# A change to a kernel

A Trainium2 kernel in raw Bass. Each change is traced through the code before it is run; then its result is given, and at the end why.

## The inputs

From the reference program:

~~~python
D_MODEL = 2048
BATCH = 1
SEQ = 256
DEPTH = 1
CONV_CH = 1024
CONV_K = 31
N_HEADS = 8
QK_NOPE = 128
QK_ROPE = 64
V_HEAD = 128
QK_HEAD = QK_NOPE + QK_ROPE
Q_LORA = 768
KV_LORA = 512
ATTN_CH = N_HEADS * V_HEAD
MIX_WIDTH = CONV_CH + ATTN_CH
IN_COLS = 2 * CONV_CH + Q_LORA + KV_LORA + QK_ROPE
ROPE_THETA = 10000.0
Q_BLOCK = 128
D_FF = ((8 * D_MODEL // 3 + 255) // 256) * 256
EPS = 1e-6
POOL_WIDTH = D_MODEL // 2
POOL_WINDOWS = (2, 4, 8, 16)
POOL_GROUP = POOL_WIDTH // len(POOL_WINDOWS)
LRU_WIDTH = D_MODEL // 2
LRU_HEADS = 8
LRU_HEAD_DIM = LRU_WIDTH // LRU_HEADS
CONV_WIDTH = 4
LRU_C = 8.0
MIX_WIDTH_2 = POOL_WIDTH + LRU_WIDTH
IN_PROJ_WIDTH = POOL_WIDTH + 2 * LRU_WIDTH
PEER_HEADS = 8
PEER_N_KEYS = 128
PEER_N_EXPERTS = PEER_N_KEYS * PEER_N_KEYS
PEER_D_KEY = 256
PEER_HALF = PEER_D_KEY // 2
PEER_TOPK = 16
PEER_CHUNK = 128
_drawn_inputs = setup_inputs
def setup_inputs(seed=0):
    out = dict(first_inputs(seed))
    for name, value in second_inputs(seed + 1).items():
        if name != "x":
            out[name + "_2"] = value
    return out
def setup_inputs(seed=0):
    import zlib
    import numpy as np
    out = dict(_drawn_inputs(seed))
    spreads = {}
    factors = {'conv_ln_b': 3.154,
     'norm1_g_2': 3.928,
     'pool_b_2': 7.617,
     'pool_scale_2': 18.987,
     'conv_b_2': 12.506,
     'gate_a_b_2': 64.0,
     'gate_x_b_2': 50.406,
     'norm2_g_2': 30.272,
     'norm_f_g_2': 7.851}
    for name, (base, spread) in spreads.items():
        noise = np.random.default_rng([zlib.crc32(name.encode()), seed]).standard_normal(out[name].shape)
        drawn = base * np.exp(spread * noise) if base else spread * noise
        out[name] = __import__('jax').numpy.asarray(drawn.astype(out[name].dtype))
    for name, factor in factors.items():
        out[name] = (out[name] * factor).astype(out[name].dtype)
    return out
~~~

## The kernel

This version passes the check below. Parts that the changes do not touch are left out, as marked.

~~~python
from contextlib import ExitStack
import numpy as np
import concourse.bass as bass
from concourse import mybir
ALU = mybir.AluOpType
ACT = mybir.ActivationFunctionType
AX = mybir.AxisListType
F32 = mybir.dt.float32
F32R = mybir.dt.float32r
I32 = mybir.dt.int32
U32 = mybir.dt.uint32
P = 128
S = 256
TT = S // P
D = 2048
DT = D // P
# ... lines 17 to 30 left out
POOL_WINDOWS = (2, 4, 8, 16)
WMAX = max(POOL_WINDOWS)
LRU_C = 8.0
LCONV = 4
PH = 8
NKEY = 128
# ... lines 37 to 44 stand in the diff
CG = 256
HCH = 16
CHUNKS = [(c, min(HCH, FT - c)) for c in range(0, FT, HCH)]
def unit_plan():
    seq = [("in1", 26, True), ("kraw", 1, False), ("uq", HEADS, False), ("ukv", HEADS // 2, False), ("out1", 16, True)]
    for j, (_, n) in enumerate(CHUNKS):
# ... lines 51 to 57 left out
        for _ in range(n):
# ... lines 59 to 66 left out
UNIT0, PIECE0, PLAIN0, FREE, LOADS = unit_plan()
NORMS = (("q", QLT), ("kv", KVT), ("ln", CT), ("conv", CT), ("attn", 8), ("post", 16),
         ("ffn", 16), ("postf", 16), ("n1", 16), ("n2", 16))
NI = {name: n for n, (name, _) in enumerate(NORMS)}
# ... lines 71 to 82 left out
def param_columns():
    at, col = {}, 0
# ... lines 85 to 89 left out
def build(nc, A, out):
    PC, NPARAM = param_columns()
    n_param_dmas = sum(len(t) for t in PARAM_TILES)
    with ExitStack() as ctx:
        def sem(name):
            return ctx.enter_context(nc.semaphore(name))
        base = -(-nc.sbuf_base // 64) * 64
# ... lines 97 to 103 stand in the diff
            return nc.alloc_sbuf_tensor_at(name, shape, dt, offset=place[region] + 4 * start)
        raw = sb("raw", "raw", 0, [P, RING, UNIT])
        whi = sb("whi", "whi", 0, [P, 4, KU, P], F32R)
        wlo = sb("wlo", "wlo", 0, [P, 4, KU, P], F32R)
        xhi = sb("xhi", "xhi", 0, [P, DT, S], F32R)
        xlo = sb("xlo", "xlo", 0, [P, DT, S], F32R)
        res = sb("res", "res", 0, [P, DT, S])
        tmp = sb("tmp", "tmp", 0, [P, DT, S])
        mix = sb("mix", "mix", 0, [P, DT, S])
        r_at = [0]
        def keep(name, shape, dt=F32):
            n = int(np.prod(shape[1:]))
            t = sb(name, "rest", r_at[0], shape, dt)
            r_at[0] += -(-n // 8) * 8
            assert r_at[0] <= 4736
            return t
        par = keep("par", [P, NPARAM])
        ident = keep("ident", [P, P])
        ones = keep("ones", [P, P])
        rotT = keep("rotT", [P, P])
        freq_row = keep("freq_row", [1, P])
        mask = keep("mask", [P, 3, P])
        meansq = keep("meansq", [P, S])
        invms = keep("invms", [P, S])
        rstd = keep("rstd", [P, S])
        small = keep("small", [P, 64])
# ... lines 130 to 137 stand in the diff
        sq_sum = keep("sq_sum", [P, 2, S])
        sq_r = keep("sq_r", [P, 2, 2, S])
        CPAD = CONV_K - 1
        prow = sb("prow", "tmp", 0, [P, len(PARAM_TILES), P])
        xin = sb("xin", "mix", 0, [P, TT, D])
        xn = sb("xn", "arena", 0, [P, TT, D])
        xsq = sb("xsq", "xlo", 0, [P, TT, D])
# ... lines 145 to 165 left out
        l_x = sb("l_x", "arena", 2176, [P, 8, LPAD + S])
        l_i = sb("l_i", "arena", 2176, [P, 8, S])
        l_gelu = sb("l_gelu", "arena", 4248, [P, 8, S])
        l_xc = sb("l_xc", "arena", 6296, [P, 8, S])
        win = sb("win", "arena", 8344, [P, WMAX + S])
        win2 = sb("win2", "arena", 8616, [P, WMAX + S])
        edge = sb("edge", "arena", 8888, [P, len(POOL_WINDOWS), WMAX])
# ... lines 173 to 199 stand in the diff
        pos_in = sem("pos_in")
        slot_full = [sem(f"slot_full{n}") for n in range(RING)]
        w_hi = sem("w_hi")
        w_lo = sem("w_lo")
        piece_used = sem("piece_used")
        plain_used = sem("plain_used")
# ... lines 206 to 221 left out
        norm_inv = sem("norm_inv")
# ... lines 223 to 253 left out
        zgain_in = sem("zgain_in")
        rstd_T = sem("rstd_T")
        rstd_tok = sem("rstd_tok")
# ... lines 257 to 279 left out
        tok_T = sem("tok_T")
        tok_r = sem("tok_r")
        key_T = sem("key_T")
        key_ready = sem("key_ready")
        wq_ready = sem("wq_ready")
        sc_done = sem("sc_done")
        sc_ready = sem("sc_ready")
        sel_max = sem("sel_max")
# ... lines 288 to 299 stand in the diff
        fin_out = sem("fin_out")
        stored = sem("stored")
        dve_step = sem("dve_step")
        const_step = sem("const_step")
        def landed(unit):
# ... lines 305 to 323 left out
        def in2_unit(g):
            name, first = ("in2a", 0) if g < 8 else ("in2b", 8) if g < 11 else ("in2c", 11)
# ... lines 326 to 328 left out
        def _(sp):
            for t in range(TT):
                sp.dma_start(xin[:, t, :], A["x"][0, t * P:(t + 1) * P, :]).then_inc(x_in[t], 16)
            def slot_free(unit, i=None, step=0):
# ... lines 333 to 336 left out
                if i is None:
                    sp.wait_ge(s, count)
                else:
                    sp.wait_ge(s, i * step + (count - step))
# ... lines 341 to 345 left out
            def group(unit, w, cols):
                for half in range(2):
                    slot_free(unit + half)
                    split_unit(unit + half, block_of(w, half * KU, KU, cols))
            def groups(unit, n, parts, halves_first=False):
                for m in range(4):
                    j, half = (m % 2, m // 2) if halves_first else (m // 2, m % 2)
                    w, cols, step, k0, k = parts[j]
# ... lines 354 to 384 left out
            for a in range(2):
                sp.dma_start(plain(u, DT, 2, ROPE)[:, :, a, :], block_of(A["w_in"], 0, DT, c, ROPE))\
                    .then_inc(slot_full[u % RING], 16)
            for m in range(HEADS):
# ... lines 389 to 391 left out
                for a in range(2):
                    for at, c, m in ((a * NOPE, 0, NOPE), (2 * NOPE + a * ROPE, NOPE, ROPE)):
                        src = block_of(A["w_uq"], half * QLT // 2, QLT // 2, (2 * n + a) * QK + c, m)
                        sp.dma_start(w[:, :, at:at + m], src).then_inc(slot_full[u % RING], 16)
            for n in range(HEADS // 2):
# ... lines 397 to 399 left out
                sp.dma_start(plain(u, KVT, c), block_of(A["w_ukv"], 0, KVT, n * c, c)).then_inc(slot_full[u % RING], 16)
# ... lines 401 to 410 left out
            for n, w in enumerate(("gate_a_w_2", "gate_x_w_2")):
                u = UNIT0["gates"] + n
                slot_free(u)
                sp.dma_start(plain(u, 8, P), A[w][0].rearrange("h p c -> p h c")).then_inc(slot_full[u % RING], 16)
            for n in range(8, 12):
                if n == 11:
                    u = UNIT0["pool"]
                    slot_free(u)
                    sp.dma_start(plain(u, 4, 2, 2 * P), A["pool_w_2"][0].rearrange("g (k p) c -> p g k c", p=P))\
                        .then_inc(slot_full[u % RING], 16)
                group(in2_unit(n), A["w_in_2"], IN2_COLS[n])
            groups(UNIT0["out2"], 4, [(A["w_out_2"], j * CG, 2 * CG, 0, KU) for j in range(2)])
            for n, w in enumerate(("peer_keys1_2", "peer_keys2_2")):
                u = UNIT0["keys"] + n
# ... lines 425 to 440 stand in the diff
            steps = [0]
            def link(ins):
                steps[0] += 1
                ins.then_inc(const_step, 1)
                pool.wait_ge(const_step, steps[0])
# ... lines 446 to 466 left out
            nc.gpsimd.memset(halfpi[:], float(np.pi / 2)).then_inc(const_ready, 1)
# ... lines 468 to 470 left out
            for m, name in enumerate(WIDE):
# ... lines 472 to 477 left out
                nc.gpsimd.tensor_tensor(sq_sum[:], a, b, ALU.add).then_inc(sq_added, 1)
                pool.wait_ge(sq_added, 7 * m + 1)
                with pool.Fori(1, 4) as i:
                    for j in range(2):
                        pool.wait_ge(norm_sq, i * 2 + (n + j + 1))
                        pool.sem_inc(pool_step, 1)
                        a = sq_r[:, j] if sq is None else two_tiles(sq, j, i)
                        nc.gpsimd.tensor_tensor(sq_sum[:], sq_sum[:], a, ALU.add).then_inc(sq_added, 1)
                        pool.wait_ge(sq_added, i * 2 + (7 * m + j))
                        pool.sem_inc(pool_step, 1)
                if name in POOL_LO:
                    u, n = UNIT0[POOL_LO[name]], PIECE0[POOL_LO[name]]
                    for q in range(4):
                        w = raw[:, (u + q // 2) % RING, 0:KU * CG].rearrange("p (k f c) -> p k f c", k=KU, f=2)
# ... lines 492 to 513 stand in the diff
            pe.wait_ge(const_ready, 2)
            def x_tiles(src, t, f4, bank):
                for f in range(4):
                    c = (f4 * 4 + f) * P
                    last = nc.tensor.transpose(bank[:, f * P:(f + 1) * P], src[:, t, c:c + P], ident[:])
                return last
            for n in range(8):
                t, f4 = n // 4, n % 4
# ... lines 522 to 524 left out
                x_tiles(xin, t, f4, pg[n % 3]).then_inc(x_T, 1)
# ... lines 526 to 531 left out
            for n in range(8):
                t, f4 = n // 4, n % 4
# ... lines 534 to 536 left out
                x_tiles(xn, t, f4, pl[1 + n % 3]).then_inc(xn_T, 1)
            def norm_total(n, sq):
                tiles = NORMS[n][1]
                if n:
                    pe.wait_ge(norm_inv, n)
# ... lines 542 to 546 left out
            def wide_total(name):
                n = NI[name]
                pe.wait_ge(norm_inv, n)
                pe.wait_ge(sq_added, 7 * (WIDE.index(name) + 1))
                mm(pnorm, ones[:], sq_sum[:, 0, :], start=True, stop=False)
                mm(pnorm, ones[:], sq_sum[:, 1, :], start=False, stop=True).then_inc(norm_sum, 1)
# ... lines 553 to 567 left out
            def group(piece, banks, rest=None, **k):
                half_group(piece, 0, banks, **k)
                if rest:
                    pe.wait_ge(*rest)
                half_group(piece + 2, 1, banks, **k)
            PAIRS = (pl[0:2], pl[2:4])
# ... lines 574 to 659 left out
            for hd in range(HEADS):
# ... lines 661 to 674 left out
                mm(pg[1 + hd % 2][:, P:S], v_tok[:, 1, v], probT[:, b + S:b + S + P], start=False, stop=True,
                   skip_group_check=True).then_inc(o_done, 1)
# ... lines 677 to 723 left out
            pe.sem_inc(plain_used, 2)
# ... lines 725 to 728 left out
            pe.wait_ge(slot_full[u % RING], landed(u))
# ... lines 730 to 741 left out
            pe.sem_inc(plain_used, 1)
# ... lines 743 to 749 left out
            for n in range(4):
                u = UNIT0["keys"] + n // 2
                pe.wait_ge(slot_full[u % RING], landed(u))
                if n == 3:
                    pe.wait_ge(key_ready, 1)
                for f in range(4):
                    last = nc.tensor.transpose(pg[n % 3][:, f * P:(f + 1) * P], plain(u, PH, P)[:, n % 2 * 4 + f, :], ident[:])
                last.then_inc(key_T, 1)
            pe.wait_ge(key_T, 4)
# ... lines 759 to 799 stand in the diff
            def copy(o, i):
                return nc.scalar.activation(o, i, ACT.Copy)
            def four(bank):
                return bank[:].rearrange("p (a b) -> p a b", a=4)
            def two(bank):
                return bank[:].rearrange("p (a b) -> p a b", a=2)
            def norm_squares(n, src, sq):
                tiles = NORMS[n][1]
                for t in range(0, tiles, 4):
                    e = min(t + 4, tiles)
                    activation(sq[:, t:e, :], src[:, t:e, :], ACT.Square).then_inc(norm_sq, 1)
            def norm_root(n):
                act.wait_ge(norm_inv, n + 1)
                if n:
                    act.wait_ge(norm_out, tiles_before(n))
                activation(rstd[:], invms[:], ACT.Sqrt).then_inc(norm_rstd, 1)
            def weights_hi(unit, piece, k=KU, i=None, step=0, halves=(0, 1)):
                for half in halves:
                    u = unit + half
                    act.wait_ge(slot_full[u % RING], landed(u) if i is None else i * (2 * step) + landed(u))
                    w = raw[:, u % RING, 0:k * CG].rearrange("p (k f c) -> p k f c", k=k, f=2)
                    for f in range(2):
                        n = piece + 2 * half + f
                        if n >= 4:
                            act.wait_ge(piece_used, n - 3 if i is None else i * step + (n - 3))
                        copy(whi[:, n % 4, 0:k, :], w[:, :, f, :]).then_inc(w_hi, 1)
            def input_hi(ready, gain):
                for t4 in range(0, DT, 4):
# ... lines 828 to 831 left out
                    for t in (t4, t4 + 2):
                        activation(tmp[:, t:t + 2, :], res[:, t:t + 2, :], ACT.Square).then_inc(norm_sq, 1)
            for t in range(TT):
                act.wait_ge(x_in[t], 16)
                activation(xsq[:, t, :], xin[:, t, :], ACT.Square, accum_out=x_stat[:, t:t + 1]).then_inc(x_sq, 1)
                for f4 in range(4):
                    n = 4 * t + f4
                    act.wait_ge(x_T, n + 1)
                    copy(res[:, f4 * 4:f4 * 4 + 4, t * P:(t + 1) * P], four(pg[n % 3])).then_inc(res_ready, 1)
# ... lines 841 to 866 left out
            PAIRS = (pl[0:2], pl[2:4])
# ... lines 868 to 911 left out
            def exponentials(hd):
# ... lines 913 to 917 left out
                activation(prob[:, b:b + P], score[:, b:b + P], ACT.Exp, bias=small[:, m:m + 1],
                           accum_out=small[:, m + 2:m + 3]).then_inc(exp_ready, 1)
                activation(prob[:, b + P:b + 3 * P], score[:, b + P:b + 3 * P], ACT.Exp, bias=small[:, m + 1:m + 2],
                           accum_out=small[:, m + 3:m + 4]).then_inc(exp_ready, 1)
# ... lines 922 to 950 left out
            def layer(name, turns, ready, dst, sq):
                u, n = UNIT0[name], PIECE0[name]
                def out(g, i=None):
                    done = n + 6 if g == 0 and i is None else n + 4 * (g + 1)
# ... lines 955 to 1039 left out
            for hd in range(8):
                activation(l_r[:, hd, :], l_r[:, hd, :], ACT.Exp, scale=small[:, 8 + hd:9 + hd]).then_inc(decay, 1)
# ... lines 1042 to 1049 left out
            act.wait_ge(piece_used, PIECE0["out2"])
            for t in range(0, DT, 4):
                act.wait_ge(*((pool_y, t + 4) if t < 8 else (lru_y, t - 4)))
                copy(xhi[:, t:t + 4, :], mix[:, t:t + 4, :]).then_inc(x_hi, 1)
# ... lines 1054 to 1056 left out
            def query_input(g, i=None):
                act.wait_ge(z_scaled, g + 1 if i is None else i * 2 + (g + 1))
                copy(two_tiles(zhi, g, i), two_tiles(mix, g, i)).then_inc(z_hi, 1)
                if g >= 2 or i is not None:
                    k = 7 * WIDE.index("n2") + g - 2
                    act.wait_ge(sq_added, max(k, 7 * WIDE.index("n2") + 1) if i is None else i * 2 + k)
                activation(sq_r[:, g % 2], two_tiles(res, g, i), ACT.Square).then_inc(norm_sq, 1)
# ... lines 1064 to 1073 left out
                query_input(0, i)
            weights_hi(UNIT0["wq"], PIECE0["wq"])
            query_input(7)
            for n in range(4):
                act.wait_ge(key_T, n + 1)
                copy(keysT[:, 4 * n:4 * n + 4, :], four(pg[n % 3])).then_inc(key_ready, 1)
# ... lines 1080 to 1114 stand in the diff
        def _(dve):
            V = nc.vector
            steps = [0]
            def link(ins):
                steps[0] += 1
                ins.then_inc(dve_step, 1)
                dve.wait_ge(dve_step, steps[0])
            def norm_inverse(n, d):
# ... lines 1123 to 1126 left out
                V.reciprocal(invms[:], meansq[:]).then_inc(norm_inv, 1)
# ... lines 1128 to 1135 left out
            def weights_lo(unit, piece, k=KU, i=None, step=0, between=None, halves=(0, 1)):
                for half in halves:
                    u = unit + half
                    w = raw[:, u % RING, 0:k * CG].rearrange("p (k f c) -> p k f c", k=k, f=2)
                    for f in range(2):
                        n = piece + 2 * half + f
                        dve.wait_ge(w_hi, n + 1 if i is None else i * step + (n + 1))
                        V.tensor_tensor(wlo[:, n % 4, 0:k, :], w[:, :, f, :], whi[:, n % 4, 0:k, :].bitcast(F32), ALU.subtract)\
                            .then_inc(w_lo, 1)
                        if between:
                            between()
# ... lines 1147 to 1158 left out
            c_ = cosT[:]
# ... lines 1160 to 1171 left out
            for n in range(8):
                t, f4 = n // 4, n % 4
# ... lines 1174 to 1307 left out
            for c, (t0, n) in enumerate(CHUNKS):
                u, pc = UNIT0[f"gu{c}"], PIECE0[f"gu{c}"]
                def scale_gates(i=None):
                    k = pairs + 1
                    done = pc + 6 if i is None and c == 0 else pc + 4
# ... lines 1313 to 1350 left out
                def down_out(g, i=None):
                    dve.wait_ge(piece_used, pd + 4 * (g + 1) if i is None else i * 8 + (pd + 4 * (g + 1)))
                    for f in range(2):
                        t = 2 * g + f
                        d = tmp[:, t, :] if i is None else tmp[:, bass.ds(i * 4 + t, 1), :].rearrange("p a b -> p (a b)")
                        bank = pl[2 * (g % 2) + f][:, 0:S]
# ... lines 1357 to 1420 left out
            def pool_group(g):
                w = POOL_WINDOWS[g]
                dve.wait_ge(in2_ready, 2 + 4 + g + 1)
                for f in (2 * g, 2 * g + 1):
                    cur, other, spare, step = p_u[:, f, :], win[:], win2[:], 1
                    while step < w:
                        link(V.tensor_tensor(other[:, step:], cur[:, step:], cur[:, 0:WMAX + S - step], ALU.add))
                        cur, other, spare, step = other, spare, other, 2 * step
# ... lines 1429 to 1475 left out
            def out2_out(g, i=None):
# ... lines 1477 to 1482 left out
                dve.wait_ge(out2_ready, 2 + g + 1 if i is None else i * 2 + (2 + g + 1))
# ... lines 1484 to 1487 left out
            def query_input(g, i=None):
                dve.wait_ge(z_hi, g + 1 if i is None else i * 2 + (g + 1))
# ... lines 1490 to 1505 left out
            def wide(ap, axis, shape):
                return ap.unsqueeze(axis).broadcast_to(shape)
            def best(sets):
                for s, rest, v, ix in sets:
                    last = V.max(v[:, 0:8], s)
                link(last)
                for s, rest, v, ix in sets:
                    V.max_index(ix[:, 0:8], v[:, 0:8], s)
                    last = V.match_replace(rest, v[:, 0:8], s, NEG)
                link(last)
                for s, rest, v, ix in sets:
                    last = V.max(v[:, 8:16], rest)
                link(last)
# ... lines 1519 to 1616 stand in the diff
                dve.sem_inc(fin_inv, 1)
# ... lines 1618 to 1625 stand in the diff
        'conv_b_2', 'gate_a_w_2', 'gate_a_b_2', 'gate_x_w_2', 'gate_x_b_2', 'lru_lambda_2', 'w_out_2', 'norm2_g_2',
        'peer_wq_2', 'peer_keys1_2', 'peer_keys2_2', 'peer_u_2', 'peer_v_2', 'norm_f_g_2']
def kernel(**inputs):
    import concourse.bacc as bacc
    from concourse.bass_utils import run_bass_kernel_spmd
# ... lines 1631 to 1640 left out
~~~

## The check

Each version is built for the chip and then run in the instruction-level simulator with its race detector on. The run must end, and the outputs must be finite and agree with the reference within bounds. A version can fail by a data race, a semaphore race, a deadlock, NaN or inf, wrong values, a read of memory that it has not written, or a refusal by the build. The simulator fills memory that was never written with NaN and refuses most reads of bytes that still belong to an earlier tile.

## Change 1, to the kernel above

~~~diff
--- before.py
+++ after.py
@@ -37,8 +37,31 @@
 TOPK = 16
 HSLOTS = TT * TOPK
 SLOTS = PH * HSLOTS
-GR = 4
 NEG = -3.0e38
+HROWS = PH * TOPK
+def row_order():
+    order = [("u", 0, n, k) for n in range(PH) for k in range(TOPK)]
+    for n in range(PH):
+        for k in range(TOPK):
+            order += [("u", 1, n, k), ("v", 0, n, k)]
+    return order + [("v", 1, n, k) for n in range(PH) for k in range(TOPK)]
+ROW_ORDER = row_order()
+ROW_AT = {what: j for j, what in enumerate(ROW_ORDER)}
+ROWS_FIRST = 5
+ROWS_ALL = 17
+ROWS_GROW = 64
+def row_buffers():
+    before, uses, plan = {}, {}, []
+    ring = list(range(ROWS_FIRST))
+    for j in range(len(ROW_ORDER)):
+        if j == ROWS_GROW:
+            ring = list(range(ROWS_FIRST, ROWS_ALL)) + ring[j % ROWS_FIRST:] + ring[:j % ROWS_FIRST]
+        b = ring[j % ROWS_FIRST if j < ROWS_GROW else (j - ROWS_GROW) % ROWS_ALL]
+        uses[b] = uses.get(b, 0) + 1
+        plan.append((b, uses[b], before.get(b, 0)))
+        before[b] = j + 1
+    return plan
+ROW_PLAN = row_buffers()
 RING = 4
 UNIT = 2048
 KU = 8
@@ -97,7 +120,7 @@
         place = {}
         at = base
         for name, words in (("raw", RING * UNIT), ("whi", 4 * 1024), ("wlo", 4 * 1024), ("xhi", DT * S), ("xlo", DT * S),
-                            ("res", DT * S), ("tmp", DT * S), ("mix", DT * S), ("arena", 10240), ("rest", 4736)):
+                            ("res", DT * S), ("tmp", DT * S), ("mix", DT * S), ("arena", 10240), ("rest", 4736), ("spare", 960)):
             place[name] = at
             at += words * 4
         def sb(name, region, start, shape, dt=F32):
@@ -130,8 +153,6 @@
         x_stat = keep("x_stat", [P, 6])
         halfpi = keep("halfpi", [P, 1])
         iota16 = keep("iota16", [P, TOPK])
-        idx_r = keep("idx_r", [P, GR], I32)
-        w_r = keep("w_r", [P, HSLOTS])
         gate = keep("gate", [P, SLOTS])
         expert = keep("expert", [P, SLOTS], I32)
         dots = keep("dots", [P, SLOTS])
@@ -173,27 +194,32 @@
         p_d = tmp[:, 0:8, :]
         l_m = tmp[:, 8:16, :]
         l_r = mix[:, 8:16, :]
-        zc = sb("zc", "arena", 0, [P, TT, D])
-        acc = sb("acc", "arena", TT * D, [P, TT, D])
-        keysT = sb("keysT", "arena", 2 * TT * D, [P, 2 * PH, NKEY])
+        acc = sb("acc", "arena", 0, [P, TT, D])
+        keysT = sb("keysT", "arena", TT * D, [P, 2 * PH, NKEY])
+        gain_d = sb("gain_d", "arena", TT * D + 2 * PH * NKEY, [P, D])
         zhi = sb("zhi", "tmp", 0, [P, DT, S], F32R)
         zlo = sb("zlo", "mix", 0, [P, DT, S], F32R)
-        row = [sb(f"row{n}", ("res", "xlo")[n // 2], n % 2 * D, [P, D]) for n in range(GR)]
-        qh = sb("qh", "xhi", 0, [P, 2, 2, S])
-        sc = sb("sc", "xhi", 1024, [P, 2, 4, NKEY])
-        work = sb("work", "xhi", 2048, [P, 4, NKEY])
-        cand = sb("cand", "xhi", 2560, [P, TT, TOPK * TOPK])
-        cand2 = sb("cand2", "xhi", 3072, [P, TT, TOPK * TOPK])
-        top_v = sb("top_v", "xhi", 3584, [P, 4, TOPK])
-        top_i = sb("top_i", "xhi", 3648, [P, 4, TOPK], U32)
-        top_f = sb("top_f", "xhi", 3712, [P, 4, TOPK])
-        ctop = sb("ctop", "xhi", 3776, [P, TT, TOPK])
-        cpos = sb("cpos", "xhi", 3808, [P, TT, TOPK], U32)
-        cposi = sb("cposi", "xhi", 3840, [P, 2, TT, TOPK], I32)
-        cposf = sb("cposf", "xhi", 3904, [P, 2, TT, TOPK])
-        gain_f = sb("gain_f", "raw", 0, [P, D])
-        pl = [ctx.enter_context(nc.psum_tensor(f"pl{n}", [P, 512], F32)) for n in range(4)]
-        pg = [ctx.enter_context(nc.psum_tensor(f"pg{n}", [P, 512], F32)) for n in range(4)]
+        homes = [("xlo", 0), ("xlo", D), ("arena", 10240 - D), ("res", 0), ("res", D)]
+        homes += [("raw", n * UNIT) for n in range(RING)]
+        homes += [(region, n * D) for region in ("whi", "wlo", "tmp", "mix") for n in range(2)]
+        row = [sb(f"row{n}", region, start, [P, D]) for n, (region, start) in enumerate(homes)]
+        qh = sq_r
+        sc = [sb(f"sc{t}", "xhi", t * 2 * PH * NKEY, [P, PH, 2, NKEY]) for t in range(TT)]
+        work = sb("work", "spare", 0, [P, 2, NKEY])
+        cand = sb("cand", "spare", 256, [P, TOPK * TOPK])
+        cand2 = sb("cand2", "spare", 512, [P, TOPK * TOPK])
+        top_v = sb("top_v", "spare", 768, [P, 2, TOPK])
+        top_i = sb("top_i", "spare", 800, [P, 2, TOPK], U32)
+        top_f = sb("top_f", "spare", 832, [P, 2, TOPK])
+        ctop = sb("ctop", "spare", 864, [P, TOPK])
+        cpos = sb("cpos", "spare", 880, [P, TOPK], U32)
+        cposi = sb("cposi", "spare", 896, [P, 2, TOPK], I32)
+        cposf = sb("cposf", "spare", 928, [P, 2, TOPK])
+        pl_all = ctx.enter_context(nc.psum_tensor("pl", [P, 2048], F32))
+        pg_all = ctx.enter_context(nc.psum_tensor("pg", [P, 2048], F32))
+        pl = [pl_all[:, n * 512:(n + 1) * 512] for n in range(4)]
+        pg = [pg_all[:, n * 512:(n + 1) * 512] for n in range(4)]
+        z_at = (pg_all, pl_all)
         pnorm = pg[3][:, 0:S]
         x_in = [sem(f"x_in{t}") for t in range(TT)]
         par_in = sem("par_in")
@@ -288,12 +314,12 @@
         sel_exp = sem("sel_exp")
         sel_ready = sem("sel_ready")
         gain_in = sem("gain_in")
-        idx_copied = sem("idx_copied")
         pool_step = sem("pool_step")
-        row_full = [sem(f"row_full{n}") for n in range(GR)]
+        row_full = [sem(f"row_full{n}") for n in range(ROWS_ALL)]
         row_used = sem("row_used")
         act_ready = sem("act_ready")
-        w_copied = sem("w_copied")
+        weight_ready = sem("weight_ready")
+        z_ready = sem("z_ready")
         fin_sq = sem("fin_sq")
         fin_inv = sem("fin_inv")
         fin_rstd = sem("fin_rstd")
@@ -425,16 +451,15 @@
                 slot_free(u)
                 sp.dma_start(plain(u, PH, P), A[w][0].rearrange("h p c -> p h c")).then_inc(slot_full[u % RING], 16)
             sp.wait_ge(lru_y, 8)
-            for t in range(TT):
-                sp.dma_start(zc[:, t, :], A["norm2_g_2"].broadcast_to([P, D])).then_inc(zgain_in, 16)
+            sp.dma_start(gain_d[:], A["norm2_g_2"].broadcast_to([P, D])).then_inc(zgain_in, 16)
             groups(UNIT0["wq"], 4, [(A["peer_wq_2"], j * CG, 2 * CG, 0, KU) for j in range(2)])
-            sp.wait_ge(w_lo, FREE[-1][1])
-            sp.dma_start(gain_f[:], A["norm_f_g_2"].rearrange("(a n) -> a n", a=1).broadcast_to([P, D])).then_inc(gain_in, 16)
+            sp.wait_ge(z_ready, TT)
+            sp.dma_start(gain_d[:], A["norm_f_g_2"].rearrange("(a n) -> a n", a=1).broadcast_to([P, D])).then_inc(gain_in, 16)
             for t in range(TT):
                 for half in range(2):
                     c = slice(half * D // 2, (half + 1) * D // 2)
                     sp.wait_ge(fin_out, 2 * t + half + 1)
-                    sp.dma_start(out[0, t * P:(t + 1) * P, c], zc[:, t, c]).then_inc(stored, 16)
+                    sp.dma_start(out[0, t * P:(t + 1) * P, c], acc[:, t, c]).then_inc(stored, 16)
             sp.wait_ge(stored, 2 * 16 * TT)
         @block.gpsimd
         def _(pool):
@@ -492,22 +517,20 @@
                         pool.wait_ge(w_hi, n + q + 1)
                         nc.gpsimd.tensor_tensor(wlo[:, (n + q) % 4], w[:, :, q % 2, :], whi[:, (n + q) % 4].bitcast(F32),
                                                 ALU.subtract).then_inc(w_lo, 1)
-            for n, table in enumerate(("peer_u_2", "peer_v_2")):
-                with pool.Fori(0, PH) as hd:
-                    for j in range(HSLOTS):
-                        done = n * SLOTS + j
-                        if n == 0 and j % TOPK == 0:
-                            pool.wait_ge(sel_ready, hd * TT + (j // TOPK + 1))
-                            pool.sem_inc(pool_step, 1)
-                        pool.wait_ge(row_used, hd * HSLOTS + (done + 1))
-                        pool.sem_inc(pool_step, 1)
-                        nc.gpsimd.tensor_copy(idx_r[:, j % GR:j % GR + 1], expert[:, bass.ds(hd * HSLOTS + j, 1)])\
-                            .then_inc(idx_copied, 1)
-                        pool.wait_ge(idx_copied, hd * HSLOTS + (done + 1))
-                        pool.sem_inc(pool_step, 1)
-                        nc.gpsimd.indirect_dma_start(row[j % GR][:], None, A[table][0],
-                                                     bass.IndirectOffsetOnAxis(ap=idx_r[:, j % GR:j % GR + 1], axis=0))\
-                            .then_inc(row_full[j % GR], 16)
+            for j, (table, t, n, k) in enumerate(ROW_ORDER):
+                b, _, used = ROW_PLAN[j]
+                if table == "u" and k == 0:
+                    pool.wait_ge(sel_ready, t * PH + n + 1)
+                if j == 3:
+                    pool.wait_ge(tok_r, 8)
+                if j == ROWS_GROW:
+                    pool.wait_ge(sc_ready, 2 * PH)
+                if used:
+                    pool.wait_ge(row_used, used)
+                at = t * HROWS + n * TOPK + k
+                nc.gpsimd.indirect_dma_start(row[b][:], None, A["peer_u_2" if table == "u" else "peer_v_2"][0],
+                                             bass.IndirectOffsetOnAxis(ap=expert[:, at:at + 1], axis=0))\
+                    .then_inc(row_full[b], 16)
         @block.tensor
         def _(pe):
             mm = nc.tensor.matmul
@@ -759,41 +782,59 @@
             pe.sem_inc(plain_used, 2)
             wide_total("n2")
             pe.wait_ge(z_lo, 8)
-            def peer_scores(j, i=None):
-                pe.wait_ge(wq_ready, j + 3 if i is None else i * 2 + (j + 3))
-                if i is not None:
-                    pe.wait_ge(sc_ready, i * 2 + (j - 1))
+            def queries(n):
+                bank, first = pl[n % 2], PIECE0["wq"] + 4 * n
+                pe.wait_ge(wq_ready, n + 1)
+                for half in range(2):
+                    for f in range(2):
+                        m = first + 2 * half + f
+                        q = bank[:, f * S:(f + 1) * S]
+                        pe.wait_ge(w_hi, m + 1)
+                        for t in range(KU):
+                            x = half * KU + t
+                            mm(q, whi[:, m % 4, t, :], zhi[:, x, :], start=(half == 0 and f == 0 and t == 0), stop=False,
+                               skip_group_check=True)
+                            mm(q, whi[:, m % 4, t, :], zlo[:, x, :], start=False, stop=False, skip_group_check=True)
+                        pe.wait_ge(w_lo, m + 1)
+                        for t in range(KU):
+                            last = mm(q, wlo[:, m % 4, t, :], zhi[:, half * KU + t, :], start=False,
+                                      stop=(half == 1 and t == KU - 1), skip_group_check=True)
+                        last.then_inc(piece_used, 1)
+            def peer_scores(n):
+                pe.wait_ge(wq_ready, n + 3)
+                if n >= 2:
+                    pe.wait_ge(sc_ready, 2 * (n - 1))
                 for m in range(4):
                     t, half = m // 2, m % 2
-                    n = half * PH + j
-                    keys = keysT[:, n, :] if i is None else keysT[:, bass.ds(i * 2 + n, 1), :].rearrange("p a b -> p (a b)")
-                    last = mm(pg[j][:, m * P:(m + 1) * P], qh[:, j, half, t * P:(t + 1) * P], keys, start=True, stop=True)
+                    last = mm(pl[2 + n % 2][:, m * P:(m + 1) * P], qh[:, n % 2, half, t * P:(t + 1) * P], keysT[:, half * PH + n, :],
+                              start=True, stop=True)
                 last.then_inc(sc_done, 1)
-            pe.wait_ge(wq_ready, 1)
-            group(PIECE0["wq"], PAIRS[0], xh=zhi, xl=zlo)
+            queries(0)
             pe.wait_ge(key_ready, 4)
             peer_scores(0)
             for t in range(TT):
-                last = nc.tensor.transpose(pl[2][:, t * P:(t + 1) * P], rstd[:, t * P:(t + 1) * P], ident[:])
+                last = nc.tensor.transpose(pl[3][:, t * P:(t + 1) * P], rstd[:, t * P:(t + 1) * P], ident[:])
             last.then_inc(rstd_T, 1)
+            pe.wait_ge(norm_inv, NI["n2"] + 1)
             for m in range(8):
                 t, f4 = m // 4, m % 4
-                if m >= 2:
+                if m == 4:
+                    pe.wait_ge(rstd_tok, 1)
+                elif m == 5:
+                    pe.wait_ge(sc_ready, 2)
+                elif m >= 6:
                     pe.wait_ge(tok_r, m - 1)
+                bank = pg[f4] if t == 0 else pl[3 - m % 2]
                 for f in range(4):
-                    last = nc.tensor.transpose(pg[1 + m % 2][:, f * P:(f + 1) * P],
+                    last = nc.tensor.transpose(bank[:, f * P:(f + 1) * P],
                                                res[:, f4 * 4 + f, t * P:(t + 1) * P], ident[:])
                 last.then_inc(tok_T, 1)
-            pe.wait_ge(rstd_tok, 1)
-            pe.wait_ge(wq_ready, 2)
-            group(PIECE0["wq"] + 4, PAIRS[1], xh=zhi, xl=zlo)
+            queries(1)
             pe.wait_ge(tok_r, 8)
             peer_scores(1)
-            with pe.Fori(1, PH // 2) as i:
-                for j in range(2):
-                    pe.wait_ge(wq_ready, i * 2 + (j + 1))
-                    group(PIECE0["wq"] + 4 * j, PAIRS[j], xh=zhi, xl=zlo, i=i, step=8)
-                    peer_scores(j, i)
+            for n in range(2, PH):
+                queries(n)
+                peer_scores(n)
         @block.scalar
         def _(act):
             activation = nc.scalar.activation
@@ -1080,35 +1121,45 @@
             norm_root(NI["n2"])
             def score_copy(n):
                 act.wait_ge(sc_done, n + 1)
-                if n >= 2:
-                    act.wait_ge(sel_max, TT * (n - 1))
-                copy(sc[:, n % 2], four(pg[n % 2])).then_inc(sc_ready, 1)
-            def gate_exp(n):
-                act.wait_ge(sel_max, TT * (n + 1))
-                g = gate[:, n * HSLOTS:(n + 1) * HSLOTS]
+                bank = four(pl[2 + n % 2])
+                for t in range(TT):
+                    copy(sc[t][:, n], bank[:, 2 * t:2 * t + 2]).then_inc(sc_ready, 1)
+            def gate_exp(t, n):
+                act.wait_ge(sel_max, t * PH + n + 1)
+                at = t * HROWS + n * TOPK
+                g = gate[:, at:at + TOPK]
                 activation(g, g, ACT.Exp).then_inc(sel_exp, 1)
+            def gelu_dots(t, half):
+                act.wait_ge(row_used, ROW_AT["u", t, half * 4 + 3, TOPK - 1] + 1)
+                at = t * HROWS + half * 4 * TOPK
+                d = dots[:, at:at + 4 * TOPK]
+                activation(d, d, ACT.Gelu_apprx_tanh).then_inc(act_ready, 1)
             weights_hi(UNIT0["wq"] + 2, PIECE0["wq"] + 4)
             score_copy(0)
             act.wait_ge(rstd_T, 1)
-            copy(small[:, 56:56 + TT], pl[2][:, 0:TT * P].rearrange("p (t c) -> p t c", t=TT)[:, :, 0]).then_inc(rstd_tok, 1)
-            for n in range(8):
-                act.wait_ge(tok_T, n + 1)
-                t, f4 = n // 4, n % 4
-                copy(acc[:, t, f4 * 512:(f4 + 1) * 512], pg[1 + n % 2][:]).then_inc(tok_r, 1)
-            for n in range(1, PH + 2):
+            copy(small[:, 56:56 + TT], pl[3][:, 0:TT * P].rearrange("p (t c) -> p t c", t=TT)[:, :, 0]).then_inc(rstd_tok, 1)
+            for m in range(8):
+                act.wait_ge(tok_T, m + 1)
+                t, f4 = m // 4, m % 4
+                copy(acc[:, t, f4 * 512:(f4 + 1) * 512], pg[f4] if t == 0 else pl[3 - m % 2]).then_inc(tok_r, 1)
+            for n in range(1, PH):
                 if n + 1 < PH:
                     weights_hi(UNIT0["wq"] + 2 * (n + 1), PIECE0["wq"] + 4 * (n + 1))
-                if n < PH:
-                    score_copy(n)
-                if n >= 2:
-                    gate_exp(n - 2)
+                score_copy(n)
             for n in range(PH):
-                act.wait_ge(row_used, GR + (n + 1) * HSLOTS)
-                d = dots[:, n * HSLOTS:(n + 1) * HSLOTS]
-                activation(d, d, ACT.Gelu_apprx_tanh).then_inc(act_ready, 1)
+                gate_exp(0, n)
+                if n == 5:
+                    gelu_dots(0, 0)
+            gate_exp(1, 0)
+            gelu_dots(0, 1)
+            for n in range(1, PH):
+                gate_exp(1, n)
+                if n == 5:
+                    gelu_dots(1, 0)
+            gelu_dots(1, 1)
             for t in range(TT):
-                act.wait_ge(row_used, GR + 2 * SLOTS - (TT - 1 - t) * TOPK)
-                activation(zc[:, t, :], acc[:, t, :], ACT.Square, accum_out=small[:, 32 + t:33 + t]).then_inc(fin_sq, 1)
+                act.wait_ge(row_used, ROW_AT["v", t, PH - 1, TOPK - 1] + 1)
+                activation(acc[:, t, :], z_at[t][:], ACT.Square, accum_out=small[:, 32 + t:33 + t]).then_inc(fin_sq, 1)
                 act.wait_ge(fin_inv, t + 1)
                 activation(small[:, 36 + t:37 + t], small[:, 34 + t:35 + t], ACT.Sqrt).then_inc(fin_rstd, 1)
         @block.vector
@@ -1519,98 +1570,76 @@
                 for s, rest, v, ix in sets:
                     last = V.max_index(ix[:, 8:16], v[:, 8:16], rest)
                 link(last)
-            def best_keys(n, t):
-                dve.wait_ge(sc_ready, n + 1)
-                best([(sc[:, n % 2, m, :], work[:, m, :], top_v[:, m, :], top_i[:, m, :]) for m in (2 * t, 2 * t + 1)])
-                V.tensor_copy(top_f[:, 2 * t:2 * t + 2, :], top_i[:, 2 * t:2 * t + 2, :])
-                link(V.tensor_tensor(cand[:, t, :].rearrange("p (a b) -> p a b", a=TOPK),
-                                     wide(top_v[:, 2 * t, :], 2, [P, TOPK, TOPK]),
-                                     wide(top_v[:, 2 * t + 1, :], 1, [P, TOPK, TOPK]), ALU.add))
-            def choose(n, t):
-                best([(cand[:, t, :], cand2[:, t, :], ctop[:, t, :], cpos[:, t, :])])
-                ci = cpos[:, t, :].bitcast(I32)
-                V.tensor_scalar(cposi[:, 0, t, :], ci, 4, None, ALU.logical_shift_right)
-                link(V.tensor_scalar(cposi[:, 1, t, :], ci, 15, None, ALU.bitwise_and))
-                at = n * HSLOTS + t * TOPK
-                V.tensor_tensor(gate[:, at:at + TOPK], ctop[:, t, :], ctop[:, t, 0:1].broadcast_to([P, TOPK]), ALU.subtract)\
+            def best_keys(t, n):
+                dve.wait_ge(sc_ready, 2 * n + t + 1)
+                best([(sc[t][:, n, m, :], work[:, m, :], top_v[:, m, :], top_i[:, m, :]) for m in range(2)])
+                V.tensor_copy(top_f[:], top_i[:])
+                link(V.tensor_tensor(cand[:].rearrange("p (a b) -> p a b", a=TOPK),
+                                     wide(top_v[:, 0, :], 2, [P, TOPK, TOPK]),
+                                     wide(top_v[:, 1, :], 1, [P, TOPK, TOPK]), ALU.add))
+            def choose(t, n):
+                best([(cand[:], cand2[:], ctop[:], cpos[:])])
+                ci = cpos[:].bitcast(I32)
+                V.tensor_scalar(cposi[:, 0, :], ci, 4, None, ALU.logical_shift_right)
+                link(V.tensor_scalar(cposi[:, 1, :], ci, 15, None, ALU.bitwise_and))
+                at = t * HROWS + n * TOPK
+                V.tensor_tensor(gate[:, at:at + TOPK], ctop[:], ctop[:, 0:1].broadcast_to([P, TOPK]), ALU.subtract)\
                     .then_inc(sel_max, 1)
-                link(V.tensor_copy(cposf[:, :, t, :], cposi[:, :, t, :]))
+                link(V.tensor_copy(cposf[:], cposi[:]))
                 full = [P, TOPK, TOPK]
                 j16 = iota16[:].unsqueeze(1).broadcast_to(full)
-                picks = [c_[:, t, :].rearrange("p (k j) -> p k j", k=TOPK) for c_ in (cand, cand2)]
+                picks = [c_[:].rearrange("p (k j) -> p k j", k=TOPK) for c_ in (cand, cand2)]
                 for half in range(2):
-                    last = V.tensor_tensor(picks[half], wide(cposf[:, half, t, :], 2, full), j16, ALU.is_equal)
+                    last = V.tensor_tensor(picks[half], wide(cposf[:, half, :], 2, full), j16, ALU.is_equal)
                 link(last)
                 for half in range(2):
-                    last = V.tensor_tensor(picks[half], picks[half], wide(top_f[:, 2 * t + half, :], 1, full), ALU.mult)
+                    last = V.tensor_tensor(picks[half], picks[half], wide(top_f[:, half, :], 1, full), ALU.mult)
                 link(last)
                 for half in range(2):
-                    last = V.tensor_reduce(cposf[:, half, t, :], picks[half], AX.X, ALU.add)
+                    last = V.tensor_reduce(cposf[:, half, :], picks[half], AX.X, ALU.add)
                 link(last)
-                V.scalar_tensor_tensor(expert[:, at:at + TOPK], cposf[:, 0, t, :], float(NKEY), cposf[:, 1, t, :],
+                V.scalar_tensor_tensor(expert[:, at:at + TOPK], cposf[:, 0, :], float(NKEY), cposf[:, 1, :],
                                        ALU.mult, ALU.add).then_inc(sel_ready, 1)
-                dve.wait_ge(sel_ready, n * TT + t + 1)
-            def products(n, t, part):
-                first = n * HSLOTS + t * TOPK + part * TOPK // 2
-                for j in range(first, first + TOPK // 2):
-                    dve.wait_ge(row_full[j % GR], 16 * (j // GR + 1))
-                    r = row[j % GR][:]
-                    V.tensor_tensor_reduce(r, r, zc[:, t, :], 1.0, 0.0, ALU.mult, ALU.add, dots[:, j:j + 1]).then_inc(row_used, 1)
+                dve.wait_ge(sel_ready, t * PH + n + 1)
+            def product(t, n, k):
+                j = ROW_AT["u", t, n, k]
+                b, use, _ = ROW_PLAN[j]
+                at = t * HROWS + n * TOPK + k
+                dve.wait_ge(row_full[b], 16 * use)
+                V.tensor_tensor_reduce(row[b][:], row[b][:], z_at[t][:], 1.0, 0.0, ALU.mult, ALU.add, dots[:, at:at + 1])\
+                    .then_inc(row_used, 1)
+            def accumulate(t, n, k):
+                j = ROW_AT["v", t, n, k]
+                b, use, _ = ROW_PLAN[j]
+                at = t * HROWS + n * TOPK + k
+                dve.wait_ge(row_full[b], 16 * use)
+                first = n == 0 and k == 0
+                if first:
+                    dve.wait_ge(row_used, ROW_AT["u", t, PH - 1, TOPK - 1] + 1)
+                else:
+                    dve.wait_ge(row_used, j if t else j - 1)
+                V.scalar_tensor_tensor(z_at[t][:], row[b][:], dots[:, at:at + 1], acc[:, t, :] if first else z_at[t][:],
+                                       ALU.mult, ALU.add).then_inc(row_used, 1)
             def queries(n):
                 dve.wait_ge(piece_used, PIECE0["wq"] + 4 * (n + 1))
                 if n >= 2:
                     dve.wait_ge(sc_done, n - 1)
                 for half in range(2):
-                    last = V.tensor_tensor(qh[:, n % 2, half, :], pl[2 * (n % 2) + half][:, 0:S], rstd[:], ALU.mult)
+                    last = V.tensor_tensor(qh[:, n % 2, half, :], pl[n % 2][:, half * S:(half + 1) * S], rstd[:], ALU.mult)
                 last.then_inc(wq_ready, 1)
-            weights_lo(UNIT0["wq"] + 2, PIECE0["wq"] + 4)
-            queries(0)
-            best_keys(0, 0)
-            choose(0, 0)
-            dve.wait_ge(tok_r, 8)
-            dve.sem_inc(row_used, GR)
-            best_keys(0, 1)
-            choose(0, 1)
-            def input_tokens(t):
-                dve.wait_ge(rstd_tok, 1)
-                dve.wait_ge(zgain_in, 16 * TT)
-                link(V.scalar_tensor_tensor(zc[:, t, :], acc[:, t, :], small[:, 56 + t:57 + t], zc[:, t, :], ALU.mult, ALU.mult))
-            input_tokens(0)
-            for n in range(PH):
-                for t in range(TT):
-                    products(n, t, 0)
-                    if t == 0 and n == 0:
-                        queries(1)
-                        input_tokens(1)
-                    if n + 1 < PH:
-                        best_keys(n + 1, t)
-                    products(n, t, 1)
-                    if n + 1 < PH:
-                        choose(n + 1, t)
-                    m = n + 3 if n else t + 2
-                    if m < PH:
-                        weights_lo(UNIT0["wq"] + 2 * m, PIECE0["wq"] + 4 * m, halves=(t,) if n else (0, 1))
-                if n + 2 < PH:
-                    queries(n + 2)
-                if n == PH - 2:
-                    dve.wait_ge(sel_exp, PH)
-                    g3 = gate[:].rearrange("p (s k) -> p s k", k=TOPK)
-                    link(V.tensor_reduce(small[:, 0:PH * TT], g3, AX.X, ALU.add))
-                    link(V.reciprocal(small[:, 0:PH * TT], small[:, 0:PH * TT]))
-                    link(V.tensor_tensor(g3, g3, wide(small[:, 0:PH * TT], 2, [P, PH * TT, TOPK]), ALU.mult))
-            dve.wait_ge(act_ready, PH)
-            link(V.tensor_tensor(dots[:], gate[:], dots[:], ALU.mult))
-            with dve.Fori(0, PH) as n:
-                V.tensor_copy(w_r[:], dots[:, bass.ds(n * HSLOTS, HSLOTS)]).then_inc(w_copied, 1)
-                dve.wait_ge(w_copied, n + 1)
-                for j in range(HSLOTS):
-                    t = j // TOPK
-                    dve.wait_ge(row_full[j % GR], n * (16 * HSLOTS // GR) + 16 * (SLOTS // GR + j // GR + 1))
-                    V.scalar_tensor_tensor(acc[:, t, :], row[j % GR][:], w_r[:, j:j + 1], acc[:, t, :], ALU.mult, ALU.add)\
-                        .then_inc(row_used, 1)
-                    dve.wait_ge(row_used, n * HSLOTS + (GR + SLOTS + j + 1))
-            dve.wait_ge(gain_in, 16)
-            for t in range(TT):
+            def row_weights(t, half):
+                first = t * HROWS + half * 4 * TOPK
+                s4 = small[:, 8 * half:8 * half + 4]
+                g3 = gate[:, first:first + 4 * TOPK].rearrange("p (s k) -> p s k", k=TOPK)
+                dve.wait_ge(sel_exp, t * PH + half * 4 + 4)
+                link(V.tensor_reduce(s4, g3, AX.X, ALU.add))
+                link(V.reciprocal(s4, s4))
+                link(V.tensor_tensor(g3, g3, wide(s4, 2, [P, 4, TOPK]), ALU.mult))
+                dve.wait_ge(act_ready, 2 * t + half + 1)
+                w = slice(first, first + 4 * TOPK)
+                link(V.tensor_tensor(dots[:, w], gate[:, w], dots[:, w], ALU.mult))
+            def final(t):
+                dve.wait_ge(gain_in, 16)
                 dve.wait_ge(fin_sq, t + 1)
                 link(V.tensor_scalar(small[:, 34 + t:35 + t], small[:, 32 + t:33 + t], 1.0 / D, EPS, ALU.mult, ALU.add))
                 link(V.reciprocal(small[:, 34 + t:35 + t], small[:, 34 + t:35 + t]))
@@ -1618,8 +1647,58 @@
                 dve.wait_ge(fin_rstd, t + 1)
                 for half in range(2):
                     c = slice(half * D // 2, (half + 1) * D // 2)
-                    V.scalar_tensor_tensor(zc[:, t, c], acc[:, t, c], small[:, 36 + t:37 + t], gain_f[:, c], ALU.mult, ALU.mult)\
+                    V.scalar_tensor_tensor(acc[:, t, c], z_at[t][:, c], small[:, 36 + t:37 + t], gain_d[:, c], ALU.mult, ALU.mult)\
                         .then_inc(fin_out, 1)
+            weights_lo(UNIT0["wq"] + 2, PIECE0["wq"] + 4)
+            queries(0)
+            best_keys(0, 0)
+            choose(0, 0)
+            dve.wait_ge(rstd_tok, 1)
+            dve.wait_ge(zgain_in, 16)
+            dve.wait_ge(tok_r, 4)
+            V.scalar_tensor_tensor(pg_all[:], pg_all[:], small[:, 56:57], gain_d[:], ALU.mult, ALU.mult).then_inc(z_ready, 1)
+            dve.wait_ge(z_ready, 1)
+            queries(1)
+            for n in range(PH):
+                t1, n1 = (0, n + 1) if n + 1 < PH else (1, 0)
+                for q in range(4):
+                    for k in range(4 * q, 4 * q + 4):
+                        product(0, n, k)
+                    if q == 0:
+                        best_keys(t1, n1)
+                    elif q == 1:
+                        choose(t1, n1)
+                    m = 2 * n + q // 2 + 1
+                    if q % 2:
+                        if 2 <= m < PH:
+                            queries(m)
+                        if m + 1 < PH:
+                            weights_lo(UNIT0["wq"] + 2 * (m + 1), PIECE0["wq"] + 4 * (m + 1))
+                if n == 5:
+                    row_weights(0, 0)
+            dve.wait_ge(sc_ready, 2 * PH)
+            dve.wait_ge(tok_r, 8)
+            V.scalar_tensor_tensor(pl_all[:], acc[:, 1, :], small[:, 57:58], gain_d[:], ALU.mult, ALU.mult).then_inc(z_ready, 1)
+            dve.wait_ge(z_ready, 2)
+            for n in range(PH):
+                for k in range(TOPK):
+                    product(1, n, k)
+                    accumulate(0, n, k)
+                    if n + 1 < PH and k == 3:
+                        best_keys(1, n + 1)
+                    if n + 1 < PH and k == 7:
+                        choose(1, n + 1)
+                    if n == 0 and k == 7:
+                        row_weights(0, 1)
+                    if n == 5 and k == 15:
+                        row_weights(1, 0)
+            row_weights(1, 1)
+            for n in range(PH):
+                for k in range(TOPK):
+                    accumulate(1, n, k)
+                    if n == 0 and k == 7:
+                        final(0)
+            final(1)
 _INS = ['x', 'positions', 'pre_mix_norm', 'w_in', 'q_norm', 'w_uq', 'kv_norm', 'w_ukv', 'conv_w', 'conv_b', 'conv_ln_g',
         'conv_ln_b', 'conv_out_norm', 'attn_out_norm', 'w_out', 'post_mix_norm', 'pre_ffn_norm', 'w_gate', 'w_up',
         'w_down', 'post_ffn_norm', 'norm1_g_2', 'w_in_2', 'pool_w_2', 'pool_b_2', 'pool_scale_2', 'conv_w_2',
~~~

### Trace

1. Inventory, in diff order.
 - Constants: `ROW_ORDER` (512 rows), `ROW_PLAN`, 5 row buffers and then 17; region `spare` of 960 words; `idx_r` and `w_r` removed.
 - Layout: `acc` at arena 0, `keysT` at 4096, `gain_d` at 6144, row 2 at 8192; `qh = sq_r`; `sc` in `xhi`. PSUM becomes `pl_all` and `pg_all`, four banks each.
 - Semaphores: 17 `row_full`, `weight_ready`, `z_ready`; `idx_copied` and `w_copied` go.
 - SP: one gain load, a reload after `z_ready`, and stores from `acc`.
 - Pool: 512 unrolled gathers indexed from `expert`.
 - PE: one bank per query pair, scores in `pl[2:4]`, tokens in `pg` and then `pl[3]`/`pl[2]`.
 - ACT: score, token, exp, gelu and final-square order. DVE: selection, products, accumulation and final.

2. Space. The words are raw 8192, whi and wlo 8192, five regions of 4096 = 20480, arena 10240, rest 4736, spare 960: 52800 words, or 211200 bytes. The Trainium skill gives about 208 KiB = 212992 bytes usable after the descriptor scratch, which leaves 1792 bytes. `nc.sbuf_base` is not printed beyond that, so no refusal is shown. Spare ends at 928 + 32 = 960. The arena is full to 10240 without overlap. Homes number 3 + 2 + 4 + 8 = 17.

3. Row plan. At j=64 the ring is `[5..16] + [4] + [0..3]`. Rows 64..75 go to fresh buffers, and j=76 goes to buffer 4, last used at j=59. `used` is then 60, and DVE increments `row_used` once per row in `ROW_ORDER` order: 128 products, then product(1)/accumulate(0) pairs, then accumulate(1). Count 60 therefore means row 59 is consumed. `16 * use` on the buffer's own semaphore never has two gathers in flight. Closed by `pool.wait_ge(row_used, used)`.

4. Are the row homes free? `sel_ready` 1 follows PE's wq work, so xlo's out2 reads and the arena tail's `win` reads are past. Rows 3 and 4 lie in `res`, which the token transposes read; j=3 waits `tok_r` 8, behind all eight transposes. Raw, whi, wlo, tmp and mix start at j=64 behind `sc_ready` 16, which follows the last scores, hence every `w_hi`, `w_lo` and matmul.

5. Does the j=64 wait deadlock? DVE issues `queries(m)` with m = 2n + q//2 + 1. At n=3, q=1 that is `queries(7)`, after product row 55, so no row beyond 63 is needed. ACT's loop reaches `score_copy(7)` without any `gate_exp` in between. For n=0, `best_keys(0,1)` wants `sc_ready` 3, supplied by scores 1 after `queries(1)`. At n=1, `best_keys(0,2)` wants 5, after `queries(2)` at n=0, q=3. The chain advances.

6. Query accumulation. Both f halves share bank `pl[n % 2]`; only half 0, f 0, t 0 starts. The Trainium skill states that the start clears the bits of the whole bank on the written quadrants, so f=1's first write overwrites and later ones add. One start per bank keeps f=0's sum. PE waits `wq_ready` n+1: two increments precede the queries, as score wait n+3 shows, so n=2 waits for `queries(0)` to drain its bank. The code of those two increments is left out.

7. `qh` aliases `sq_r`, which Pool reads for the norm. `wide_total("n2")` waits for its seven `sq_added` steps before PE's `queries(0)`, and DVE writes `qh` only after that `piece_used`. Reuse at n>=2 waits `sc_done` n-1. No overlap remains.

8. Token banks. m=0..3 use pg[0..3]: keys were drained by `key_ready` 4, pg[3] by `norm_inv`. m=4 uses pl[3] after `rstd_tok`; m=5 uses pl[2] after `sc_ready` 2; m=6 waits `tok_r` 5 and m=7 waits 6, so the copies of m=4 and m=5 are done. Scores 1 in pl[3] wait `tok_r` 8. ACT reads the same `pl[3 - m % 2]`.

9. `z_at`. The in-place scale of `pg_all` follows `tok_r` 4; the write of `pl_all` follows `sc_ready` 16, `tok_r` 8 and DVE's own last query. All 2048 columns of both are written. Each DVE instruction takes one PSUM tensor input at most: the row and gain are in SBUF. Later PE never writes pg, and ACT's square of pg meets DVE only on pl. No bank meets two engines.

10. Is z overwritten while products still read it? `accumulate(0,0,0)` waits 128, past all u0 products. The second v0 row is j=131 and waits 130, the count after row 129. `accumulate(1,0,0)` waits 383, the last u1 product. For t=1 each wait is j, the previous accumulate.

11. Weights. `choose` increments `sel_max` in (0,0..7), (1,0..7) order, as `gate_exp` assumes. `row_weights(0,0)` wants `sel_exp` 4 and `act_ready` 1; ACT gets there after `gate_exp(0,5)`, whose choice was issued at n=4, and row 64. `row_weights(0,1)` wants 8 and 2, available after row 128. (1,0) wants 12 and 3, after `gate_exp(1,5)` chosen at n=4. (1,1) wants 16 and 4, after row_used 383. Each half is weighted before its v rows are used: v0 starts after both n=5 of the first loop and, for n>=4, after (0,1).

12. Selection scratch is now single. `cand` is filled in `best_keys`, read in `choose` and overwritten as a pick after linked `best`; the next fill follows the `sel_ready` wait. Pool's index columns are guarded by `sel_ready` t*8+n+1; `choose(1,n+1)` comes at k=7, eight rows before need.

13. Gains. `gain_d` at 6144..8192 overlaps `l_gelu` and `l_xc`, loaded after `lru_y` 8. The l_xc readers are left out; lru_y counts finished outputs that depend on them. `keysT` likewise follows ACT's `lru_y` waits. The second load waits `z_ready` 2, after both scales; `final` waits `gain_in`. acc[0] is read by accumulate row 129, squared over after 384, rewritten after `fin_sq`, and stored after `fin_out`.

14. Weighing. No fault follows from printed lines. The riskiest new access is the row gather into raw/whi/tmp from j=64, closed by `pool.wait_ge(sc_ready, 2 * PH)`. Residual doubt lies in the tight space and the unseen arena readers. The forecast is a pass.

Verdict before the run: it passes the check (chance of passing: 80 in 100).

### Result

The version passed the check. It also gave the right result on a Trainium2 chip.

## Why change 1 passed

A near version deadlocked:

~~~text
DeadlockException: Deadlock detected!
simulate(): machine quiescent with 52 timeline(s) still parked — deadlock:
  core 0 I-10152: parked on SemWait { wait: SyncWait { sync_type: semaphore, id: 191, ant_name: Some("sc_done"), wait_mode: sem_ge_imm, wait_value: Some(8), wait_reg: None }, receive_overhead_ns: 4 }
  core 0 I-13008: parked on SemWait { wait: SyncWait { sync_type: semaphore, id: 203, ant_name: Some("row_full5"), wait_mode: sem_ge_imm, wait_value: Some(16), wait_reg: None }, receive_overhead_ns: 7 }
[cut]
~~~

From that version to this one (the hunks that bear on the fault; 6 others are left out):

~~~diff
--- before.py
+++ after.py
@@ -50,5 +50,5 @@
 ROWS_FIRST = 5
 ROWS_ALL = 17
-ROWS_GROW = 80
+ROWS_GROW = 64
 def row_buffers():
     before, uses, plan = {}, {}, []
@@ -205,16 +205,15 @@
         row = [sb(f"row{n}", region, start, [P, D]) for n, (region, start) in enumerate(homes)]
         qh = sq_r
-        sc0 = sb("sc0", "xhi", 0, [P, 2, 2, NKEY])
-        sc1 = sb("sc1", "xhi", 512, [P, PH, 2, NKEY])
-        work = sb("work", "xhi", 2560, [P, 2, NKEY])
-        cand = sb("cand", "xhi", 2816, [P, TOPK * TOPK])
-        cand2 = sb("cand2", "xhi", 3072, [P, TOPK * TOPK])
-        top_v = sb("top_v", "xhi", 3328, [P, 2, TOPK])
-        top_i = sb("top_i", "xhi", 3360, [P, 2, TOPK], U32)
-        top_f = sb("top_f", "xhi", 3392, [P, 2, TOPK])
-        ctop = sb("ctop", "xhi", 3424, [P, TOPK])
-        cpos = sb("cpos", "xhi", 3440, [P, TOPK], U32)
-        cposi = sb("cposi", "xhi", 3456, [P, 2, TOPK], I32)
-        cposf = sb("cposf", "xhi", 3488, [P, 2, TOPK])
+        sc = [sb(f"sc{t}", "xhi", t * 2 * PH * NKEY, [P, PH, 2, NKEY]) for t in range(TT)]
+        work = sb("work", "spare", 0, [P, 2, NKEY])
+        cand = sb("cand", "spare", 256, [P, TOPK * TOPK])
+        cand2 = sb("cand2", "spare", 512, [P, TOPK * TOPK])
+        top_v = sb("top_v", "spare", 768, [P, 2, TOPK])
+        top_i = sb("top_i", "spare", 800, [P, 2, TOPK], U32)
+        top_f = sb("top_f", "spare", 832, [P, 2, TOPK])
+        ctop = sb("ctop", "spare", 864, [P, TOPK])
+        cpos = sb("cpos", "spare", 880, [P, TOPK], U32)
+        cposi = sb("cposi", "spare", 896, [P, 2, TOPK], I32)
+        cposf = sb("cposf", "spare", 928, [P, 2, TOPK])
         pl_all = ctx.enter_context(nc.psum_tensor("pl", [P, 2048], F32))
         pg_all = ctx.enter_context(nc.psum_tensor("pg", [P, 2048], F32))
@@ -528,5 +525,5 @@
                     pool.wait_ge(tok_r, 8)
                 if j == ROWS_GROW:
-                    pool.wait_ge(sc1_ready, PH)
+                    pool.wait_ge(sc_ready, 2 * PH)
                 if used:
                     pool.wait_ge(row_used, used)
@@ -1125,9 +1122,7 @@
             def score_copy(n):
                 act.wait_ge(sc_done, n + 1)
-                if n >= 2:
-                    act.wait_ge(sel_max, n - 1)
                 bank = four(pl[2 + n % 2])
-                copy(sc0[:, n % 2], bank[:, 0:2]).then_inc(sc_ready, 1)
-                copy(sc1[:, n], bank[:, 2:4]).then_inc(sc1_ready, 1)
+                for t in range(TT):
+                    copy(sc[t][:, n], bank[:, 2 * t:2 * t + 2]).then_inc(sc_ready, 1)
             def gate_exp(t, n):
                 act.wait_ge(sel_max, t * PH + n + 1)
@@ -1668,27 +1661,21 @@
             queries(1)
             for n in range(PH):
-                for k in range(0, 4):
-                    product(0, n, k)
-                if n + 1 < PH:
-                    best_keys(0, n + 1)
-                else:
-                    best_keys(1, 0)
-                for k in range(4, 8):
-                    product(0, n, k)
-                if n + 1 < PH:
-                    choose(0, n + 1)
-                else:
-                    choose(1, 0)
-                for k in range(8, 12):
-                    product(0, n, k)
-                if n + 2 < PH:
-                    weights_lo(UNIT0["wq"] + 2 * (n + 2), PIECE0["wq"] + 4 * (n + 2))
-                for k in range(12, 16):
-                    product(0, n, k)
-                if n + 2 < PH:
-                    queries(n + 2)
+                t1, n1 = (0, n + 1) if n + 1 < PH else (1, 0)
+                for q in range(4):
+                    for k in range(4 * q, 4 * q + 4):
+                        product(0, n, k)
+                    if q == 0:
+                        best_keys(t1, n1)
+                    elif q == 1:
+                        choose(t1, n1)
+                    m = 2 * n + q // 2 + 1
+                    if q % 2:
+                        if 2 <= m < PH:
+                            queries(m)
+                        if m + 1 < PH:
+                            weights_lo(UNIT0["wq"] + 2 * (m + 1), PIECE0["wq"] + 4 * (m + 1))
                 if n == 5:
                     row_weights(0, 0)
-            dve.wait_ge(sc1_ready, PH)
+            dve.wait_ge(sc_ready, 2 * PH)
             dve.wait_ge(tok_r, 8)
             V.scalar_tensor_tensor(pl_all[:], acc[:, 1, :], small[:, 57:58], gain_d[:], ALU.mult, ALU.mult).then_inc(z_ready, 1)
~~~

The easiest place to break is the wait at row 64. Pool holds that gather behind `pool.wait_ge(sc_ready, 2 * PH)`, so all eight score groups must finish while DVE can consume only rows 0 to 63. The passing loop issues `queries(m)` with `m = 2 * n + q // 2 + 1`: `queries(7)` comes at n=3, q=1, after product row 55. ACT's `score_copy` waits only on `sc_done`, because `sc` keeps all heads and needs no selection to free a slot.

The near version put `queries(n + 2)` at the end of each trip, so `queries(7)` followed rows 80 to 95 of n=5. Row 80 was the first after `ROWS_GROW = 80`, held by `pool.wait_ge(sc1_ready, PH)`. The message fits this: `row_full5` at 16 is the first use of buffer 5, row 80, and `sc_done` at 8 is `score_copy(7)`. Each waits for the other through `queries(7)`. The attribution of the two parked instructions to DVE and ACT is read from the code.

The old `act.wait_ge(sel_max, n - 1)` would also matter at 64 (not run): score 7 would need `choose(0, 5)`, which follows row 71. The rule, from the code: whatever completes the awaited count must not depend on a gather behind that wait.

The trace in hindsight. The forecast was right. Step 5 decided it, placing `queries(7)` after row 55 and seeing no `gate_exp` before `score_copy(7)`; it did not trace the `weights_lo` calls, the last of which comes after row 47. No step that the verdict rests on proves false; step 12's "eight rows before need" counts only the products, and with the accumulates between them `choose(1, n + 1)` comes sixteen rows of `ROW_ORDER` early. Step 6's earlier `wq_ready` increments and step 13's arena readers rested on left-out lines, and step 2 could not add the base. The pass settles the build's space doubt and shows no race over those arena bytes in the simulated run; the correct chip result is reported separately.

To carry over. When a gather queue is made to wait for a later stage's full count, find the last instruction that feeds that count and check that every row consumed before it on its engine, and every slot-freeing wait on the way, lies ahead of the held gather.
